# A change to a kernel

A Trainium2 kernel in Tile. Each change is traced through the code before it is run; then its result is given, and at the end why.

## The inputs

From the reference program:

~~~python
D_MODEL = 1024
BATCH = 1
SEQ = 1024
DEPTH = 2
N_EVEN = (DEPTH + 1) // 2
N_ODD = DEPTH // 2
CHUNK = 64
EPS = 1e-6
RET_HEADS = 4
RET_DV = D_MODEL // 2 // RET_HEADS
RET_DK = RET_DV
ROPE_BASE = 10000.0
GLA_HEADS = 4
GLA_DV = D_MODEL // 2 // GLA_HEADS
GLA_DK = GLA_DV // 2
GLA_RANK = 16
GLA_TAU = 16.0
AB_SIZES = (RET_HEADS * RET_DK, RET_HEADS * RET_DK, RET_HEADS * RET_DV, RET_HEADS * RET_DV,
            GLA_HEADS * GLA_DK, GLA_HEADS * GLA_DK, GLA_HEADS * GLA_DV, GLA_HEADS * GLA_DV,
            GLA_RANK)
AB_IN = sum(AB_SIZES)
HGRN_DK = 128
HGRN_HEADS = D_MODEL // HGRN_DK
HGRN_DV = D_MODEL // HGRN_HEADS
C_IN = 4 * D_MODEL
D_FF = ((8 * D_MODEL // 3 + 255) // 256) * 256
N_EXPERTS = 8
TOP_K = 2
EXPERT_FF = 7 * D_MODEL // 2
OUT_SCALE = (2 * DEPTH) ** -0.5
kernel_name = "hybrid_retnet_gla_hgrn2_moe_trunk"
_drawn_inputs = setup_inputs
def setup_inputs(seed: int = 0) -> dict:
    key = jax.random.key(seed)
    ks = jax.random.split(key, 24)
    f32 = jnp.float32
    def nrm(k, shape, scale):
        return jax.random.normal(k, shape, f32) * scale
    def gain(k, shape):
        return 1.0 + 0.02 * jax.random.normal(k, shape, f32)
    ds = D_MODEL ** -0.5
    return {
        "x": nrm(ks[0], (BATCH, SEQ, D_MODEL), 1.0),
        "positions": jnp.broadcast_to(jnp.arange(SEQ, dtype=jnp.int32), (BATCH, SEQ)),
        "norm_mix_g": gain(ks[1], (DEPTH, D_MODEL)),
        "norm_ffn_g": gain(ks[2], (DEPTH, D_MODEL)),
        "final_norm_g": gain(ks[3], (D_MODEL,)),
        "ab_w_in": nrm(ks[4], (N_EVEN, D_MODEL, AB_IN), ds),
        "gla_w_a2": nrm(ks[5], (N_EVEN, GLA_RANK, GLA_HEADS * GLA_DK), GLA_RANK ** -0.5),
        "gla_b_a2": nrm(ks[6], (N_EVEN, GLA_HEADS * GLA_DK), 0.1),
        "ret_norm_g": gain(ks[7], (N_EVEN, RET_DV)),
        "gla_norm_g": gain(ks[8], (N_EVEN, GLA_DV)),
        "ab_w_out": nrm(ks[9], (N_EVEN, D_MODEL, D_MODEL), ds * OUT_SCALE),
        "ffn_w_gate": nrm(ks[10], (N_EVEN, D_MODEL, D_FF), ds),
        "ffn_w_up": nrm(ks[11], (N_EVEN, D_MODEL, D_FF), ds),
        "ffn_w_down": nrm(ks[12], (N_EVEN, D_FF, D_MODEL), D_FF ** -0.5 * OUT_SCALE),
        "hgrn_lb_logits": nrm(ks[13], (DEPTH, HGRN_HEADS * HGRN_DK), 0.1),
        "c_w_in": nrm(ks[14], (N_ODD, D_MODEL, C_IN), ds),
        "hgrn_norm_g": gain(ks[15], (N_ODD, HGRN_DV)),
        "c_w_out": nrm(ks[16], (N_ODD, D_MODEL, D_MODEL), ds * OUT_SCALE),
        "moe_router": nrm(ks[17], (N_ODD, D_MODEL, N_EXPERTS), ds),
        "moe_w_gate": nrm(ks[18], (N_ODD, N_EXPERTS, D_MODEL, EXPERT_FF), ds),
        "moe_w_up": nrm(ks[19], (N_ODD, N_EXPERTS, D_MODEL, EXPERT_FF), ds),
        "moe_w_down": nrm(ks[20], (N_ODD, N_EXPERTS, EXPERT_FF, D_MODEL), EXPERT_FF ** -0.5 * OUT_SCALE),
    }
def setup_inputs(seed=0):
    import zlib
    import numpy as np
    out = dict(_drawn_inputs(seed))
    spreads = {}
    factors = {'norm_mix_g': 2.733,
     'final_norm_g': 8.992,
     'gla_b_a2': 3.401,
     'ret_norm_g': 22.076,
     'gla_norm_g': 22.535,
     'hgrn_lb_logits': 6.533,
     'hgrn_norm_g': 26.876,
     'norm_ffn_g': 8.0}
    for name, (base, spread) in spreads.items():
        noise = np.random.default_rng([zlib.crc32(name.encode()), seed]).standard_normal(out[name].shape)
        drawn = base * np.exp(spread * noise) if base else spread * noise
        out[name] = __import__('jax').numpy.asarray(drawn.astype(out[name].dtype))
    for name, factor in factors.items():
        out[name] = (out[name] * factor).astype(out[name].dtype)
    return out
~~~

## The kernel

This version passes the check below. Parts that the changes do not touch are left out, as marked.

~~~python
import math
from contextlib import ExitStack, contextmanager
import numpy as np
import concourse.bass as bass
import concourse.tile as tile
from concourse import mybir
from concourse.masks import make_identity
F32 = mybir.dt.float32
F32R = mybir.dt.float32r
I32 = mybir.dt.int32
U32 = mybir.dt.uint32
U8 = mybir.dt.uint8
AF = mybir.ActivationFunctionType
OP = mybir.AluOpType
PSUM = bass.MemoryType.PSUM
T = 1024
D = 1024
HT = 512
P = 128
KB = D // P
D_FF = 2816
E_FF = 3584
N_EXP = 8
CAP = 288
TR = 96
CAPS = (256, 288, 284, 280, 272, 264, 256, 256)
BASE = [sum(CAPS[:r]) for r in range(N_EXP + 1)]
N_MAIN = BASE[N_EXP]
# ... lines 29 to 31 left out
I_MORE = N_EXP * CAP
# ... lines 33 to 37 left out
BUFS = {"s": 2, "row": 2, "vg": 4, "xr": 3, "hn": 4, "mxl": 2}
C_DEC, C_QDEC, C_KDEC, C_INV, C_BEF, C_MASK = 0, 512, 1024, 1028, 1029, 1157
N_MASK = P + 64 * 7
def shape_constants():
# ... lines 42 to 48 left out
    lg = np.log1p(-np.exp2(-5.0 - np.arange(4, dtype=np.float64)))
    rel = j[None, :] - j[:, None]
    dec = np.where(rel[:, None, :] >= 0, np.exp(np.maximum(rel, 0)[:, None, :] * lg[None, :, None]), 0.0)
    qdec = np.tile(np.exp((j[None, :] + 1.0) * lg[:, None]).reshape(1, -1), (P, 1))
    kdec = np.exp((127.0 - j)[:, None] * lg[None, :])
# ... lines 54 to 58 left out
    cdec = [float(np.exp(P * v)) for v in lg]
    return np.ascontiguousarray(f32), cdec
class Trunk:
    def __init__(self, tc, ins, consts, scratch, out):
# ... lines 63 to 66 left out
        self.hold = ()
# ... lines 68 to 73 left out
    def t(self, pool, shape, tag, bufs=None, dt=F32):
        return pool.tile(shape, dt, name=self.nm(tag), tag=tag, bufs=bufs or BUFS.get(tag))
    def pj(self, shape):
        return self.t(self.pp, shape, "pj")
    def dn(self, shape):
        return self.t(self.pp, shape, "dn")
    def defer(self, ticks, f, *a):
        self.late.append([ticks, f, a])
# ... lines 82 to 88 left out
                f(*a)
    def flush(self):
        while self.late:
            self.tick()
# ... lines 93 to 106 stand in the diff
                behind.enter_context(self.tc.issue_after(ins.ins))
            act = nc.scalar.activation(hi, st, AF.Copy)
# ... lines 109 to 117 stand in the diff
        mm(ps, l[0], r[1], start=False, stop=False)
        self.last_mm = mm(ps, l[1], r[0], start=False, stop=stop)
    def fm(self, pc, banks, xs):
        for u in range(2):
            for b in range(2):
                for n, x in enumerate(xs):
                    for k in range(4):
                        w = [a[:, k, b * P:(b + 1) * P] for a in pc[u]]
                        self.mm3(banks[b][n], w, [a[:, 4 * u + k, :] for a in x],
                                 u == 0 and k == 0, u == 1 and k == 3)
    def tm(self, ps, x, t, pc, order=None):
        rows = KB // len(pc)
        order = order or range(KB)
        for k in order:
            s = slice(t * P, (t + 1) * P)
            self.mm3(ps, [a[:, k, s] for a in x], [a[:, k % rows, :] for a in pc[k // rows]],
                     k == order[0], k == order[-1])
    def rstd(self, ss, n, parts=P):
# ... lines 136 to 141 stand in the diff
        nc = self.nc
        hn = self.t(pool, [P, D], tag)[:parts]
        ss = self.t(self.cp, [P, 1], "ss1", 4)[:parts]
        nc.scalar.activation(hn, h, AF.Square, scale=1.0 / 32.0, accum_out=ss)
        r = self.rstd(ss, 1, parts)
        nc.vector.scalar_tensor_tensor(hn, h, r, gain[:parts], op0=OP.mult, op1=OP.mult)
        return hn
    def rows_to_fm(self, ptile, rows, dst, t, blocks=((0, 4, 1.0), (4, 4, 1.0))):
        nc = self.nc
        for b, n, gain in blocks:
            ps = ptile([P, 4, P])[:, :n, :]
            for k in range(n):
                nc.tensor.transpose(ps[:, k, :], rows[:, (b + k) * P:(b + k + 1) * P], self.ident)
            hi, lo = (a[:, b:b + n, t * P:(t + 1) * P] for a in dst)
            nc.scalar.activation(hi, ps, AF.Copy, scale=gain)
            nc.vector.scalar_tensor_tensor(lo, ps, gain, hi.bitcast(F32), op0=OP.mult, op1=OP.subtract)
    def half(self):
        return tuple(self.t(self.hnp, [P, KB, HT], t, 2, F32R) for t in ("xhi", "xlo"))
# ... lines 160 to 163 left out
    def build(self, upto=9):
        nc, tc = self.nc, self.tc
        with ExitStack() as ctx:
            self.cp = cp = ctx.enter_context(self.pool("consts"))
            wp = ctx.enter_context(self.pool("w"))
            self.pp = ctx.enter_context(self.pool("ps", 4, True))
            self.wps, self.wn = [(wp, 2, 4)], 0
            self.ident = cp.tile([P, P], F32, name="ident")
            make_identity(nc, self.ident)
            self.mhalf = cp.tile([P, 4], F32, name="mhalf")
            nc.gpsimd.memset(self.mhalf, -0.5)
            with self.pool("hnp") as self.hnp:
# ... lines 176 to 182 left out
                pc = self.ffn(x)
                if upto < 3:
                    return
                self.rp = ctx.enter_context(self.pool("route", side="right"))
                with self.mix_pool(1):
                    oT = self.mix_c(x, pc)
# ... lines 189 to 193 left out
    def small_loads(self):
        nc, cp, i = self.nc, self.cp, self.i
        self.hgain = cp.tile([P, 3], F32, name="hgain")
        for n, k in enumerate(("ret_norm_g", "gla_norm_g", "hgrn_norm_g")):
# ... lines 198 to 201 left out
        nc, cp, lgt = self.nc, self.cp, self.lgt
# ... lines 203 to 234 left out
    def proj_fm(self, w, c0, x, evac):
        pc = self.piece(w, c0)
        banks = [[self.pj([P, HT]) for _ in range(2)] for _ in range(2)]
        self.fm(pc, banks, x)
        evac(banks)
    def proj_tm(self, w, c0, x, dst, func, pc=None):
        pc = pc or self.piece(w, c0)
        for t in range(8):
            ps = self.pj([P, 256])
            self.tm(ps, x[t // 4], t % 4, pc)
# ... lines 245 to 249 left out
    def scores_gated(self, units):
        nc = self.nc
        def rows():
# ... lines 253 to 255 left out
        def mask(a, n, shape):
            m = self.mk[:, a:a + n]
            return m[:, None, :].to_broadcast([P] + shape) if len(shape) == 2 else \
                m.rearrange("p (b i) -> p b i", i=shape[2])[:, None, :, :].to_broadcast([P] + shape)
        for u in units:
            u["t"], u["o"] = u["f"], 0
        for u, Q, p0, p1, _ in rows():
            for n in range(2):
                src = Q[p0:p1, :T].rearrange("p (c n b i u) -> p n c b i u", n=2, c=4, i=2, u=2)[:, n, :, :, :, 1]
                dst = Q[p0:p1, T:].rearrange("p (c b n i) -> p n c b i", n=2, b=32, i=2)[:, n]
                nc.gpsimd.tensor_copy(dst, src)
            q, f = (a[p0:p1, :T].rearrange("p (b i) -> p i b", i=2) for a in (Q, u["f"]))
            nc.vector.tensor_tensor(q[:, 1], q[:, 1], f[:, 1], op=OP.mult)
        for u, Q, _, _, A in rows():
            for hb in range(2):
                ps = self.dn([P, 4, P])
                for c4 in range(4):
                    c = 4 * hb + c4
                    nc.tensor.matmul(ps[:, c4, :], self.ck(u["K"], c), self.ck(Q, c), start=True, stop=True)
# ... lines 275 to 281 stand in the diff
                    for hb in range(2):
                        ps = self.dn([P, 4, 2, 32, 2])
                        for c4 in range(4):
                            c = 4 * hb + c4
                            q = self.ck(Q, c)
                            to = T + (c // 2) * P + 2 * (c % 2) - (c * P + 2)
                            q = bass.AP(tensor=q.tensor, offset=q.offset + 2, ap=[q.ap[0], [to, 2], [4, 32], [1, 2]])
# ... lines 289 to 294 left out
            elif n:
                for u in units:
                    h = len(u["Q"])
                    for hb in range(h):
# ... lines 299 to 301 left out
                        for c in cs:
                            nc.tensor.matmul(ps[:M, c - cs[0]], u["K"][:, c * P:c * P + M], Qv[:, :, c, :, 1, :],
                                             start=True, stop=True)
                        for i, (_, _, _, a) in enumerate(u["Q"]):
                            Av = self.A[a].rearrange("p c (b t i) -> p c b t i", t=2, i=s)[:M, cs[0]:cs[-1] + 1, :, 1, :]
                            nc.vector.copy_predicated(Av, mask(m0, 64, [len(cs), nb, s])[:M], ps[:M, :, i])
            for u in units:
                blocks = T // (2 * s)
                tv = u["t"].rearrange("p (b t) -> p b t", t=2)
                for Q, p0, p1, _ in u["Q"]:
# ... lines 312 to 316 left out
                    nc.vector.tensor_tensor(Qv, Qv, tv[p0:p1, :, 0:1].to_broadcast([p1 - p0, blocks, s]), op=OP.mult)
                Kv = u["K"].rearrange("p (b t i) -> p b t i", t=2, i=s)[:, :, 0, :]
                nc.vector.tensor_tensor(Kv, Kv, tv[:, :, 1:2].to_broadcast([P, blocks, s]), op=OP.mult)
# ... lines 320 to 323 left out
    def keys_to_rows(self, src, scale=1.0):
        nc = self.nc
        dst = self.t(self.ap, [P, 8, P], "kt", 1 + self.layer)
        for hb in range(2):
            ps = self.dn([P, 4, P])
            for c in range(4):
                nc.tensor.transpose(ps[:, c, :], self.ck(src, 4 * hb + c), self.ident)
# ... lines 331 to 348 left out
    def heads_out(self, heads, V, G, sink):
        nc, ap = self.nc, self.ap
        for hb in range(2):
            ost = self.t(ap, [P, 4, 256], "row", 1 + self.layer)
            for a, (A, inter) in enumerate(heads):
# ... lines 354 to 356 left out
                for c4 in range(4):
# ... lines 358 to 360 left out
                    for n, (l, r) in enumerate(it):
# ... lines 362 to 365 left out
                r = self.rstd(ss, 4)
# ... lines 367 to 369 left out
            sink(hb, ost)
    def to_dram(self, col):
        od = self.s["o"].rearrange("(t p) d -> p t d", p=P)
        def sink(hb, ost):
            self.nc.gpsimd.dma_start(od[:, 4 * hb:4 * hb + 4, col:col + 256], ost)
        return sink
# ... lines 376 to 383 left out
    def to_halves(self, oT, k0, gain):
        nc = self.nc
        def sink(hb, ost):
            for b in range(2):
                ps = self.dn([P, 4, P])
                for t in range(4):
                    nc.tensor.transpose(ps[:, t, :], ost[:, t, b * P:(b + 1) * P], self.ident)
                hi, lo = (a[:, k0 + b, :].rearrange("p (t i) -> p t i", t=4) for a in oT[hb])
                nc.scalar.activation(hi, ps, AF.Copy, scale=gain)
                nc.vector.scalar_tensor_tensor(lo, ps, gain, hi.bitcast(F32), op0=OP.mult, op1=OP.subtract)
        return sink
    def ab_consts(self):
        nc, ap, cp = self.nc, self.ap, self.cp
# ... lines 397 to 403 left out
    def mix_ab(self, x):
        nc, tc, ap = self.nc, self.tc, self.ap
        w = self.i["ab_w_in"][0]
        for t in range(8):
            if t == 2:
                pc = self.piece(w, 3328, 272, 2)
# ... lines 410 to 413 left out
            hn = self.norm_rows(ap, "s", h, g)
            self.rows_to_fm(self.dn, hn, x[t // 4], t % 4)
        G = self.vg()
        bt = ap.tile([P, 8, 16], F32, name="bt")
        for t in range(8):
            ps = self.pj([P, 272])
            self.tm(ps, x[t // 4], t % 4, pc)
# ... lines 421 to 499 left out
        for pr in range(2):
            Q, K = self.qq(), [self.qk() for _ in range(2)]
            Q = [Q[:, a, :T] for a in range(2)]
# ... lines 503 to 514 left out
            for a in range(2):
# ... lines 516 to 524 left out
                nc.vector.tensor_tensor(q3, q3, qdec[:, hd:hd + 1, :].to_broadcast([P, 8, P]), op=OP.mult)
# ... lines 526 to 540 left out
    def rotary_tables(self, inv):
# ... lines 542 to 547 left out
        for hf in range(2):
            nc.sync.dma_start(ri[64 * hf:64 * hf + 64, :],
                                bass.AP(tensor=pos.tensor, offset=pos.offset + hf * HT, ap=[[0, 64], [1, HT]]))
# ... lines 551 to 565 left out
        for off, dst, r in ((0.0, sin, r), (math.pi / 2, cos, nh)):
# ... lines 567 to 576 left out
            for hf in range(2):
                for a in range(2):
                    src = nl if a and not off else r
                    nc.sync.dma_start(dst[64 * a:64 * a + 64, hf * HT:(hf + 1) * HT], src[64 * hf:64 * hf + 64, :])
        return cos, sin
    def mix_c(self, x, pc):
# ... lines 583 to 585 left out
        for pr in range(4):
            def vgp(which, pc=None):
                t = self.vg()
                self.proj_tm(w, (2048, 3072)[which] + 256 * pr, x, t, (AF.Copy, AF.Silu)[which], pc)
                return t
            if pr == 0:
                V = vgp(0, pc)
# ... lines 593 to 595 left out
            us = [dict(QQ=QQ[:, a:a + 1], Q=[(QQ[:, a], 0, P, a)], K=self.qk(), f=self.qk(),
                       T=self.t(ap, [P, HT], "tt", 2)) for a in range(2)]
# ... lines 598 to 629 left out
    def outproj(self, w, src, oT, w2, pairs, done):
        nc = self.nc
        wv = w.rearrange("(k p) c -> p k c", p=P)
        wu = [[None] * 4 for _ in range(2)]
        for i, k in enumerate(pairs):
            for n in range(2):
                wu[n][k] = self.unit(wv[:, 2 * k:2 * k + 2, n * HT:(n + 1) * HT], self.wps[0] if i < 2 else w2)
        order = [2 * k + b for k in pairs for b in range(2)]
        for t in range(8):
            h = self.t(self.op, [P, D], "h", 6)
            nc.sync.dma_start(h, src[t * P:(t + 1) * P, :])
# ... lines 641 to 646 left out
            self.defer(1, done, h, t)
    def outproj_ab(self, oT, w2):
        nc = self.nc
        g = self.gain_rows(self.op, "gain", self.i["norm_ffn_g"][0])
        x = [None, None]
        def place(hn, t):
            if t % 4 == 0:
                x[t // 4] = self.half()
            self.rows_to_fm(self.dn, hn, x[t // 4], t % 4)
        def done(h, t):
            nc.gpsimd.dma_start(self.s["h0"][t * P:(t + 1) * P, :], h)
            hn = self.norm_rows(self.op, "hn", h, g)
            self.defer(max(1, 4 * (t // 4) + 3 - t), place, hn, t)
# ... lines 660 to 662 left out
    def outproj_c(self, oT, w2):
        nc = self.nc
        g = self.gain_rows(self.op, "gain", self.i["norm_ffn_g"][1])
        with self.tc.issue_after(self.last_pow.ins), self.tc.issue_after(self.mark[1].ins):
# ... lines 667 to 675 stand in the diff
    def ffn(self, x):
        nc, i = self.nc, self.i
        wg, wu, wd = (i[k][0] for k in ("ffn_w_gate", "ffn_w_up", "ffn_w_down"))
        wd = wd.rearrange("(f p) c -> p f c", p=P)
        NF2 = D_FF // 256
        with self.pool("ffn") as fp:
            g = self.gain_rows(fp, "gain", i["norm_mix_g"][1])
            def finish(h, dst, t):
                hn = self.norm_rows(fp, "hn", h, g)
                self.rows_to_fm(self.dn, hn, dst, t)
            for hf in range(2):
                hid = []
                for f2 in range(NF2):
                    ht = self.t(fp, [P, 2, HT], "hid", NF2)
                    banks = []
                    for w in (wg, wu):
                        bk = [[self.pj([P, HT])] for _ in range(2)]
                        self.fm(self.piece(w, 256 * f2), bk, [x[hf]])
                        banks.append(bk)
# ... lines 695 to 697 left out
                    hid.append(ht)
# ... lines 699 to 706 left out
                acc = [(self.dn if n > 3 else self.pj)([P, HT]) for n in range(8)]
                for f2 in range(NF2):
                    hh, hl = (self.t(fp, [P, 2, HT], t, 2, F32R) for t in ("hh", "hl"))
                    nc.scalar.activation(hh, hid[f2], AF.Copy)
                    nc.vector.tensor_tensor(hl, hid[f2], hh.bitcast(F32), op=OP.subtract)
                    for b in range(2):
                        f = 2 * f2 + b
                        wt = self.unit(wd[:, f:f + 1, :])
                        for u in range(4):
                            for n in range(2):
                                self.mm3(acc[2 * u + n], [a[:, b, u * P:(u + 1) * P] for a in (hh, hl)],
                                         [a[:, 0, n * HT:(n + 1) * HT] for a in wt], f == 0, f == 2 * NF2 - 1)
                    self.tick()
                if hf:
                    pc = self.piece(i["c_w_in"][0], 2048)
                for u in range(4):
                    r0 = hf * HT + u * P
                    for n in range(2):
                        hc = hs[u][:, n * HT:(n + 1) * HT]
                        nc.vector.tensor_tensor(hc, hc, acc[2 * u + n], op=OP.add)
                    nc.gpsimd.dma_start(self.s["h1"][r0:r0 + P, :], hs[u])
                    self.defer(1 + u, finish, hs[u], x[hf], u)
            self.flush()
        return pc
    def router_setup(self):
        nc, cp = self.nc, self.rp
# ... lines 733 to 738 stand in the diff
        nc.vector.memset(r["ones"], 1.0)
        self.iota8 = cp.tile([P, N_EXP], F32, name="iota8")
        nc.gpsimd.iota(self.iota8, pattern=[[1, N_EXP]], base=0, channel_multiplier=0,
                       allow_small_or_imprecise_dtypes=True)
# ... lines 743 to 747 left out
        r["cum"] = cp.tile([P, N_EXP], F32, name="cum")
        nc.vector.memset(r["cum"], 0.0)
        self.rows = cp.tile([P, 8, 2], I32, name="rows")
        self.pick = cp.tile([P, 3, 8, 2], F32, name="pick")
        z = cp.tile([P, N_IDX // P], I32, name="zidx")
# ... lines 753 to 765 stand in the diff
                nc.vector.tensor_copy(hT[:, 4 * b:4 * b + 4, :], ps)
# ... lines 767 to 772 stand in the diff
        lg, mx, oh1, oh2, oh, pos, jk = (s[:, 8 * n:8 * n + 8] for n in range(7))
# ... lines 774 to 780 stand in the diff
        nc.vector.tensor_copy(ef, ix[:, 0:2])
        nc.vector.tensor_scalar(oh1, self.iota8, ef[:, 0:1], None, op0=OP.is_equal)
        nc.vector.tensor_scalar(oh2, self.iota8, ef[:, 1:2], None, op0=OP.is_equal)
        nc.vector.tensor_tensor(oh, oh1, oh2, op=OP.add)
        nc.tensor.matmul(ps[:, 1, :], r["before"], oh, start=True, stop=False)
        nc.tensor.matmul(ps[:, 1, :], r["ones"], r["cum"], start=False, stop=True)
        nc.vector.tensor_copy(pos, ps[:, 1, :])
        nc.vector.tensor_tensor(r["cum"], r["cum"], oh, op=OP.add)
        for n, o in enumerate((oh1, oh2)):
            nc.vector.scalar_tensor_tensor(jk, o, 1.0, pos, op0=OP.mult, op1=OP.mult, accum_out=pp[:, n:n + 1])
        nc.vector.scalar_tensor_tensor(sp, ef, float(CAP), pp, op0=OP.mult, op1=OP.add)
        nc.vector.tensor_scalar(ov, pp, float(CAP), None, op0=OP.is_ge)
        self.where(self.rows[:, t, :], ov, self.spare[:, t, :], sp)
        for n in range(2):
            st = nc.gpsimd.indirect_dma_start(
                out=self.s["idx"], out_offset=bass.IndirectOffsetOnAxis(ap=self.rows[:, t, n:n + 1], axis=0),
                in_=self.tok[:, t:t + 1], in_offset=None)
            self.unordered(st, self.scat, "every pick has its own row")
# ... lines 799 to 802 left out
    def where(self, out, cond, a, b):
        nc = self.nc
        w = self.t(self.rp, [P] + list(b.shape)[1:], f"wh{len(b.shape)}", 2)[:b.shape[0]]
# ... lines 806 to 808 left out
    def first_expert(self):
        nc, cp, r = self.nc, self.rp, self.r
        ps = self.dn([P, N_EXP])
        nc.tensor.matmul(ps, r["ones"], r["cum"], start=True, stop=True)
        s = cp.tile([P, 3, N_EXP], F32, name="few")
        key, mx, self.head = (s[:, n, :] for n in range(3))
        ix = cp.tile([P, N_EXP], U32, name="fewix")
        nc.vector.scalar_tensor_tensor(key, ps, -8.0, self.iota8, op0=OP.mult, op1=OP.subtract)
        nc.vector.max(mx, key)
        nc.vector.max_index(ix, mx, key)
        self.order1 = cp.tile([1, 1], I32, name="order1")
        nc.vector.tensor_copy(self.order1, ix[0:1, 0:1])
        nc.vector.tensor_copy(key[:, 0:1], ix[:, 0:1])
        nc.vector.tensor_scalar(self.head, self.iota8, key[:, 0:1], HEAD, op0=OP.is_equal, op1=OP.mult)
        self.e1 = self.load_index(self.order1)
    def load_index(self, ap):
        return self.nc.values_load(ap, engines={mybir.EngineType.SP}, min_val=0, max_val=N_EXP - 1,
                                   skip_runtime_bounds_check_because=WHY)
    def rank(self):
        nc, cp, r = self.nc, self.rp, self.r
        ps = self.dn([P, N_EXP])
        nc.tensor.matmul(ps, r["ones"], r["cum"], start=True, stop=True)
        s = cp.tile([P, 7, N_EXP], F32, name="rank")
        key, srt, order, xt, run, one, th = (s[:, n, :] for n in range(7))
        self.srt, self.order, self.xt, self.run, self.one = srt, order, xt, run, one
        nc.vector.scalar_tensor_tensor(key, ps, 8.0, self.iota8, op0=OP.mult, op1=OP.subtract)
        nc.vector.tensor_tensor(key, key, self.head, op=OP.add)
        nc.vector.max(srt, key)
        ix = cp.tile([P, N_EXP], U32, name="rankix")
        nc.vector.max_index(ix, srt, key)
        nc.vector.tensor_copy(order, ix)
        self.ordn = cp.tile([1, N_EXP], I32, name="ordn")
        nc.vector.tensor_copy(self.ordn, ix[0:1, :])
# ... lines 842 to 848 left out
        for n in range(1, N_EXP):
            nc.vector.tensor_scalar(w, ef, order[:, n:n + 1], float(n), op0=OP.is_equal, op1=OP.mult)
            nc.vector.tensor_tensor(rk, rk, w, op=OP.add)
        for n in range(N_EXP):
# ... lines 853 to 870 left out
        for m in range(MAX_MORE):
            for n in range(N_EXP):
# ... lines 873 to 877 left out
        self.xn = cp.tile([1, N_EXP], I32, name="xn")
        nc.vector.tensor_copy(self.xn, run[0:1, :])
    def route_end(self):
        nc, cp, r = self.nc, self.rp, self.r
# ... lines 882 to 891 left out
    def expert_weights(self, e):
        return [self.i[k][0, bass.ds(e, 1)].rearrange("o a b -> (o a) b")
                for k in ("moe_w_gate", "moe_w_up", "moe_w_down")]
    @contextmanager
    def expert_pool(self):
        with self.pool("mx") as self.mp, self.pool("w2") as w2:
            wps = self.wps
            self.wps = [wps[0], wps[0], (w2, 2, 2)]
            yield
            self.wps = wps
    def moe(self):
        nc, tc = self.nc, self.tc
# ... lines 904 to 921 stand in the diff
        with tc.If(nx > 0):
            with self.expert_pool():
                self.further_tiles(nx)
            self.combine()
    def whole_expert(self, idx0, row0, cap, e):
        w = self.expert_weights(e)
        x = self.tokens(idx0, cap)
        self.down(self.gate_up(x, w), w, self.store_rows(row0), now=True)
    def tokens(self, idx0, cap):
        nc, mp = self.nc, self.mp
        xh, xl = (self.t(mp, [P, KB, CAP], t, 2, F32R)[:, :, :cap] for t in ("mxh", "mxl"))
        tr = P if cap <= 2 * P else TR
        cuts = [(a, min(tr, cap - a)) for a in range(0, cap, tr)]
        nr = len(cuts)
        ix = self.t(mp, [P, 3], "ix", 2, I32)
        nc.sync.dma_start(ix[:tr, :nr], self.s["idx"][bass.ds(idx0, nr * tr), :].rearrange("(j p) o -> p (j o)", p=tr))
        ixs = []
# ... lines 939 to 946 stand in the diff
                    nc.tensor.transpose(ps[:, k, :], xr[:, (4 * b + k) * P:(4 * b + k + 1) * P], self.ident[:n, :n])
                hi = xh[:, 4 * b:4 * b + 4, a:a + n]
# ... lines 949 to 964 stand in the diff
                t = self.t(mp, [P, CAP], "sl", 3)[:, :cap]
                nc.scalar.activation(t, banks[0][b][0], AF.Silu)
                nc.vector.tensor_tensor(t, t, banks[1][b][0], op=OP.mult)
                act = nc.scalar.activation(hh[:, f, :], t, AF.Copy)
                dve = nc.vector.tensor_tensor(hl[:, f, :], t, hh[:, f, :].bitcast(F32), op=OP.subtract)
            self.mark = act, dve
            self.tick()
        return hh, hl, x[2]
    def down(self, hid, w, sink, now=False):
        nc, mp = self.nc, self.mp
        NF = E_FF // P
        cap = hid[0].shape[2]
        cuts = [c[:2] for c in hid[2]]
        wd = w[2].rearrange("(f p) c -> p f c", p=P)
        if len(cuts) <= 2:
            for ch in range(2):
# ... lines 981 to 989 stand in the diff
                for j, (a, n) in enumerate(cuts):
# ... lines 991 to 997 stand in the diff
        def rows(ch, yT):
            for j, (a, n) in enumerate(cuts):
                ps = self.pj([P, 4, P])[:n]
                for d in range(4):
                    nc.tensor.transpose(ps[:, d, :], yT[:, d, a:a + n], self.ident)
                sink(ch, j, a, n, ps.rearrange("p d c -> p (d c)"))
        copies = ()
        for ch in range(2):
            acc = [self.dn([P, CAP])[:, :cap] for _ in range(4)]
            for fg in range(NF // 2):
                self.hold = copies if fg else ()
                wt = self.unit(wd[:, 2 * fg:2 * fg + 2, ch * HT:(ch + 1) * HT])
                self.hold = ()
                for b in range(2):
                    f = 2 * fg + b
                    for d in range(4):
                        self.mm3(acc[d], [a[:, b, d * P:(d + 1) * P] for a in wt], [a[:, f, :] for a in hid[:2]],
# ... lines 1015 to 1017 left out
            copies = [nc.scalar.activation(yT[:, d, :], acc[d], AF.Copy) if d % 2 else
                      nc.vector.tensor_copy(yT[:, d, :], acc[d]) for d in range(4)]
            if now and ch:
                rows(ch, yT)
            else:
                self.defer(2, rows, ch, yT)
        if now:
            self.flush()
    def store_rows(self, row0):
        def sink(ch, j, a, n, ps):
# ... lines 1028 to 1030 left out
            nc.gpsimd.dma_start(self.s["ys"][bass.ds(row0 + a, n), ch * HT:(ch + 1) * HT], y)
        return sink
    def precombine_later(self, bound):
        nc, mp, cp = self.nc, self.mp, self.rp
        self.fgain = self.gain_rows(mp, "gain", self.i["final_norm_g"])
# ... lines 1036 to 1041 left out
        def load(t):
            a = self.t(mp, [P, KB * CAP], "mxh", 2)
            b = self.t(mp, [P, KB * CAP], "mxl", 2)
            h, ys, o = a[:, :D], (a[:, D:2 * D], b[:, :D]), b[:, D:2 * D]
            nc.sync.dma_start(h, self.s["h2"][t * P:(t + 1) * P, :])
            for n in range(2):
                nc.gpsimd.indirect_dma_start(out=ys[n], out_offset=None, in_=self.s["ys"][:bound, :],
                                             in_offset=bass.IndirectOffsetOnAxis(ap=rc[:, t, n:n + 1], axis=0))
            self.defer(1 if t < 5 else 5, add, t, h, ys, o)
        def add(t, h, ys, o):
            act, dve = self.mark
            with self.tc.issue_after(dve.ins), self.tc.issue_after(act.ins):
                for n in range(2):
                    nc.vector.scalar_tensor_tensor(h, ys[n], gm[:, t, n:n + 1], h, op0=OP.mult, op1=OP.add)
                nc.gpsimd.dma_start(self.s["acc"][t * P:(t + 1) * P, :], h)
                ss = self.t(cp, [P, 1], "ss1", 4)
# ... lines 1058 to 1064 stand in the diff
        acc, gs, dst, sums, done = [], [], [], [], []
        out = self.out[0]
        slot = cp.tile([P, 3], F32, name="slot")
        nc.gpsimd.iota(slot, pattern=[[8 * ixs[0][1], 3]], base=0, channel_multiplier=8,
                       allow_small_or_imprecise_dtypes=True)
        def add(ch, j, n, ps):
            a = acc[j][:, ch * HT:(ch + 1) * HT]
            o = self.t(mp, [P, HT], "y", 3)[:n, :]
            nc.vector.scalar_tensor_tensor(a, ps, gs[j], a, op0=OP.mult, op1=OP.add)
            nc.scalar.activation(o, a, AF.Square, scale=1.0 / 32.0, accum_out=sums[j][:, ch:ch + 1])
            return a
        def sink(ch, j, _, rows, ps):
            gain = self.fgain[:rows, ch * HT:(ch + 1) * HT]
            if ch == 0:
                a = self.t(mp, [P, D], "xr", 3)[:rows, :]
                off = bass.IndirectOffsetOnAxis(ap=ixs[j][2], axis=0)
                nc.gpsimd.indirect_dma_start(out=a, out_offset=None, in_=self.s["acc"], in_offset=off)
                eg = self.t(cp, [P, 4], "egr", 3)[:rows, :]
                nc.gpsimd.indirect_dma_start(out=eg, out_offset=None, in_=self.s["eg"], in_offset=off)
                g = self.t(cp, [P, 4], "gr", 3)[:rows, :]
# ... lines 1085 to 1088 left out
                nc.vector.tensor_tensor(g[:, 3:4], slot[:rows, j:j + 1], self.srt[:rows, e:e + 1], op=OP.is_ge)
                d = self.t(cp, [P, 1], "dst", 3, I32)[:rows, :]
                nc.vector.tensor_copy(g[:, 0:1], ixs[j][2])
                nc.vector.scalar_tensor_tensor(d, g[:, 3:4], 4.0 * T, g[:, 0:1], op0=OP.mult, op1=OP.add)
                acc.append(a)
                gs.append(g[:, 2:3])
                dst.append(d)
                sums.append(self.t(cp, [P, 3], "sums", 3)[:rows, :])
                a = add(ch, j, rows, ps)
                nc.vector.tensor_tensor(a, a, gain, op=OP.mult)
                return
            a = add(ch, j, rows, ps)
            ss = sums[j]
            nc.gpsimd.tensor_tensor(ss[:, 2:3], ss[:, 0:1], ss[:, 1:2], op=OP.add)
            r = self.rstd(ss[:, 2:3], 1, rows)
            nc.scalar.activation(acc[j][:, :HT], acc[j][:, :HT], AF.Copy, scale=r)
            nc.vector.scalar_tensor_tensor(a, a, r, gain, op0=OP.mult, op1=OP.mult)
            st = nc.gpsimd.indirect_dma_start(
                out=out, out_offset=bass.IndirectOffsetOnAxis(ap=dst[j][:, :1], axis=0), in_=acc[j], in_offset=None,
                bounds_check=T - 1, oob_is_err=False)
            self.unordered(st, done, "a token has one row in an expert")
        return sink
    def further_tiles(self, nx):
        nc, tc = self.nc, self.tc
        last = N_EXP - 1
        e = self.load_index(self.ordn[0:1, last:last + 1])
        self.whole_expert(e * CAP, BASE[last], CAPS[last], e)
        with self.pool("ft") as fp:
            base = fp.tile([P, N_EXP], F32, name="xbase")
# ... lines 1118 to 1120 left out
            for n in range(N_EXP):
# ... lines 1122 to 1125 left out
            rows = self.rows.rearrange("p t n -> p (t n)")
            self.where(rows, self.ov, w, self.rowf.rearrange("p t n -> p (t n)"))
# ... lines 1128 to 1131 left out
            for t in range(8):
                for n in range(2):
                    st = nc.gpsimd.indirect_dma_start(
                        out=self.s["idx"], out_offset=bass.IndirectOffsetOnAxis(ap=dst[:, 2 * t + n:2 * t + n + 1], axis=0),
                        in_=self.tok[:, t:t + 1], in_offset=None)
                    self.unordered(st, sc, "every pick has its own row")
# ... lines 1138 to 1143 left out
            s = fp.tile([1, 3, N_EXP], F32, name="xef")
# ... lines 1145 to 1149 left out
            for n in range(N_EXP):
# ... lines 1151 to 1154 left out
            with tc.For_i(0, nx, 1) as n:
                e = nc.values_load(xe[0:1, bass.ds(n, 1)], min_val=0, max_val=N_EXP - 1,
                                   skip_runtime_bounds_check_because=WHY)
                self.whole_expert(n * CAP + I_MORE, n * CAP + N_MAIN, CAP, e)
    def combine(self):
        nc = self.nc
        with self.pool("fin") as fp:
            g = self.gain_rows(fp, "gain", self.i["final_norm_g"])
            for t in range(8):
                h = self.t(fp, [P, D], "h", 4)
                nc.sync.dma_start(h, self.s["h2"][t * P:(t + 1) * P, :])
                for n in range(2):
                    y = self.t(fp, [P, D], "yg", 4)
                    nc.gpsimd.indirect_dma_start(
                        out=y, out_offset=None, in_=self.s["ys"],
                        in_offset=bass.IndirectOffsetOnAxis(ap=self.rows[:, t, n:n + 1], axis=0))
                    nc.vector.scalar_tensor_tensor(h, y, self.gate[:, t, n:n + 1], h, op0=OP.mult, op1=OP.add)
                o = self.norm_rows(fp, "hn", h, g)
# ... lines 1173 to 1175 left out
SCRATCH = {"o": ([T, D], F32), "h0": ([T, D], F32), "h1": ([T, D], F32), "h2": ([T, D], F32), "hn2": ([T, D], F32),
           "acc": ([T, D], F32), "eg": ([T, 4], F32), "idx": ([N_IDX, 1], I32), "ys": ([N_ROWS, D], F32)}
_INS = ['x', 'positions', 'norm_mix_g', 'norm_ffn_g', 'final_norm_g', 'ab_w_in', 'gla_w_a2', 'gla_b_a2', 'ret_norm_g',
        'gla_norm_g', 'ab_w_out', 'ffn_w_gate', 'ffn_w_up', 'ffn_w_down', 'hgrn_lb_logits', 'c_w_in', 'hgrn_norm_g',
        'c_w_out', 'moe_router', 'moe_w_gate', 'moe_w_up', 'moe_w_down']
def kernel(**inputs):
# ... lines 1182 to 1186 left out
    for name, a in [(n, np.ascontiguousarray(inputs[n])) for n in _INS] + [("f32c", f32c)]:
        arrays[f"in_{name}_dram"] = a
        ins[name] = nc.dram_tensor(f"in_{name}_dram", a.shape, mybir.dt.from_np(a.dtype), kind="ExternalInput").ap()
# ... lines 1190 to 1195 left out
~~~

## The check

Each version is built for the chip and then run in the instruction-level simulator with its race detector on. The run must end, and the outputs must be finite and agree with the reference within bounds. A version can fail by a data race, a semaphore race, a deadlock, NaN or inf, wrong values, a read of memory that it has not written, or a refusal by the build. The simulator fills memory that was never written with NaN and refuses most reads of bytes that still belong to an earlier tile. Tile gives a tile its slot at its first write; tiles of one tag take their slots in the order in which the code first writes them, while other ready work may be reordered; a deadlock over slots is found when the kernel is built.

## Change 1, to the kernel above

~~~diff
--- before.py
+++ after.py
@@ -93,14 +93,18 @@
     def bcast_rows(self, ap, n, parts=P):
         return bass.AP(tensor=ap.tensor, offset=ap.offset, ap=[[0, parts], [1, n]])
     def unit(self, src, pool=None):
-        nc = self.nc
+        return self.split(*self.load(src, pool))
+    def load(self, src, pool=None):
         if pool is None:
             pool = self.wps[self.wn % len(self.wps)]
             self.wn += 1
         wp, nst, nhl = pool
-        shape = [P, src.shape[1], src.shape[2]]
-        st = self.t(wp if nst else self.wps[0][0], shape, "wst", nst or self.wps[0][1])
-        nc.sync.dma_start(st, src)
+        st = self.t(wp if nst else self.wps[0][0], [P, src.shape[1], src.shape[2]], "wst", nst or self.wps[0][1])
+        self.nc.sync.dma_start(st, src)
+        return st, wp, nhl
+    def split(self, st, wp, nhl):
+        nc = self.nc
+        shape = list(st.shape)
         hi, lo = (self.t(wp, shape, t, nhl, F32R) for t in ("whi", "wlo"))
         with ExitStack() as behind:
             for ins in self.hold:
@@ -109,9 +113,9 @@
             dve = nc.vector.tensor_tensor(lo, st, hi.bitcast(F32), op=OP.subtract)
         self.mark = act, dve
         return hi, lo
-    def piece(self, w, c0, n=256, rows=4):
+    def piece(self, w, c0, n=256, rows=4, unit=None):
         wv = w.rearrange("(k p) c -> p k c", p=P)
-        return [self.unit(wv[:, k:k + rows, c0:c0 + n]) for k in range(0, KB, rows)]
+        return [(unit or self.unit)(wv[:, k:k + rows, c0:c0 + n]) for k in range(0, KB, rows)]
     def mm3(self, ps, l, r, start, stop):
         mm = self.nc.tensor.matmul
         mm(ps, l[0], r[0], start=start, stop=False)
@@ -136,6 +140,7 @@
         nc = self.nc
         r = self.t(self.cp, [P, 4], "rstd", 6)[:parts, :n]
         nc.gpsimd.tensor_scalar(r, ss, 1.0, EPS, op0=OP.mult, op1=OP.add)
+        self.last_rstd = r
         self.last_pow = nc.gpsimd.tensor_tensor(r, r, self.mhalf[:parts, :n], op=OP.pow)
         return r
     def norm_rows(self, pool, tag, h, gain, parts=P):
@@ -275,7 +280,7 @@
                 nc.vector.copy_predicated(A[:, 4 * hb:4 * hb + 4, :], mask(0, P, [4, P]), ps)
         for n, s in enumerate(LEVELS):
             nb = 64 // s
-            M = P - s if s >= 32 else P
+            M = P - s
             m0 = P + 64 * n
             if n == 1:
                 for u, Q, _, _, A in rows():
@@ -667,9 +672,10 @@
             self.router_setup()
         def done(h, t):
             nc.gpsimd.dma_start(self.s["h2"][t * P:(t + 1) * P, :], h)
+            ps = self.logits(h)
             hn = self.norm_rows(self.op, "hn", h, g)
             nc.gpsimd.dma_start(self.s["hn2"][t * P:(t + 1) * P, :], hn)
-            self.route(hn, t)
+            self.route(ps, self.last_rstd, t)
         self.outproj(self.i["c_w_out"][0], self.s["h1"], oT, w2, (0, 1, 2, 3), done)
         self.flush()
         self.route_end()
@@ -733,6 +739,9 @@
         r = self.r = {}
         r["w"] = cp.tile([P, KB, N_EXP], F32, name="wr")
         nc.gpsimd.dma_start(r["w"], self.i["moe_router"][0].rearrange("(k p) e -> p k e", p=P))
+        gain = cp.tile([P, KB], F32, name="wrg")
+        nc.gpsimd.dma_start(gain, self.i["norm_ffn_g"][1].rearrange("(k p) -> p k", p=P))
+        nc.gpsimd.tensor_tensor(r["w"], r["w"], gain[:, :, None].to_broadcast([P, KB, N_EXP]), op=OP.mult)
         r["before"] = cp.tile([P, P], F32, name="before")
         nc.gpsimd.dma_start(r["before"], self.c["f32"][:, C_BEF:C_BEF + P])
         r["ones"] = cp.tile([P, P], F32, name="ones")
@@ -753,13 +762,13 @@
         nc.gpsimd.memset(z, 0)
         nc.gpsimd.dma_start(self.s["idx"].rearrange("(p n) o -> p (n o)", p=P), z)
         self.scat = []
-    def route(self, hn, t):
-        nc, tc, r, cp = self.nc, self.tc, self.r, self.rp
+    def logits(self, h):
+        nc, r = self.nc, self.r
         hT = self.t(self.op, [P, KB, P], "kt", 2)
         for b in range(2):
             ps = self.dn([P, 4, P])
             for k in range(4):
-                nc.tensor.transpose(ps[:, k, :], hn[:, (4 * b + k) * P:(4 * b + k + 1) * P], self.ident)
+                nc.tensor.transpose(ps[:, k, :], h[:, (4 * b + k) * P:(4 * b + k + 1) * P], self.ident)
             if b:
                 nc.scalar.activation(hT[:, 4 * b:4 * b + 4, :], ps, AF.Copy)
             else:
@@ -767,6 +776,9 @@
         ps = self.dn([P, 2, N_EXP])
         for k in range(KB):
             nc.tensor.matmul(ps[:, 0, :], hT[:, k, :], r["w"][:, k, :], start=k == 0, stop=k == KB - 1)
+        return ps
+    def route(self, ps, rstd, t):
+        nc, tc, r, cp = self.nc, self.tc, self.r, self.rp
         if t == TILES_SEEN:
             self.first_expert()
         s = self.t(cp, [P, 80], "rs", 2)
@@ -774,7 +786,7 @@
         sp, ov = (s[:, 64 + 2 * n:66 + 2 * n] for n in range(2))
         top, ef, pp = (self.pick[:, n, t, :] for n in range(3))
         ix = self.t(cp, [P, 8], "rix", 2, U32)
-        nc.vector.tensor_copy(lg, ps[:, 0, :])
+        nc.vector.tensor_scalar(lg, ps[:, 0, :], rstd, None, op0=OP.mult)
         nc.vector.max(mx, lg)
         nc.vector.max_index(ix, mx, lg)
         nc.vector.tensor_copy(top, mx[:, 0:2])
@@ -904,18 +916,23 @@
         last = N_EXP - 1
         with self.expert_pool():
             e = self.e1
+            w = self.expert_weights(e)
+            pcs = [self.piece(a, 0, unit=self.load) for a in w[:2]]
             x = self.tokens(e * CAP, CAPS[0])
+            self.hold = (self.gathered,)
+            pcs = [[self.split(*u) for u in pc] for pc in pcs]
+            self.hold = ()
             self.defer(2, self.rank)
             for r in range(N_EXP):
-                w = self.expert_weights(e)
                 if r == last:
                     self.precombine_later(BASE[last])
-                hid = self.gate_up(x, w)
+                hid = self.gate_up(x, w, pcs)
                 ix = x[2]
                 if r < last:
                     e = self.load_index(self.ordn[0:1, r + 1:r + 2])
                     x = self.tokens(e * CAP, CAPS[r + 1])
                     self.down(hid, w, self.store_rows(BASE[r]))
+                    w, pcs = self.expert_weights(e), None
                 else:
                     self.down(hid, w, self.last_rows(ix, last), now=True)
         nx = nc.values_load(self.xn[0:1, 7:8], min_val=0, max_val=N_X, skip_runtime_bounds_check_because=WHY)
@@ -939,8 +956,9 @@
         for j, (a, n) in enumerate(cuts):
             ixs.append((a, n, ix[:n, j:j + 1]))
             xr = self.t(mp, [P, D], "xr", 3)[:n, :]
-            nc.gpsimd.indirect_dma_start(out=xr, out_offset=None, in_=self.s["hn2"],
-                                         in_offset=bass.IndirectOffsetOnAxis(ap=ix[:n, j:j + 1], axis=0))
+            self.gathered = nc.gpsimd.indirect_dma_start(
+                out=xr, out_offset=None, in_=self.s["hn2"],
+                in_offset=bass.IndirectOffsetOnAxis(ap=ix[:n, j:j + 1], axis=0))
             for b in range(2):
                 ps = self.pj([P, 4, P])[:, :, :n]
                 for k in range(4):
@@ -949,16 +967,16 @@
                 nc.scalar.activation(hi, ps, AF.Copy)
                 nc.vector.tensor_tensor(xl[:, 4 * b:4 * b + 4, a:a + n], ps, hi.bitcast(F32), op=OP.subtract)
         return xh, xl, ixs
-    def gate_up(self, x, w):
+    def gate_up(self, x, w, pcs=None):
         nc, mp = self.nc, self.mp
         NF = E_FF // P
         cap = x[0].shape[2]
         hh, hl = (self.t(mp, [P, NF, CAP], t, 1, F32R)[:, :, :cap] for t in ("mhh", "mhl"))
         for f2 in range(NF // 2):
             banks = []
-            for wm in w[:2]:
+            for n, wm in enumerate(w[:2]):
                 bk = [[self.pj([P, CAP])[:, :cap]] for _ in range(2)]
-                self.fm(self.piece(wm, 256 * f2), bk, [x[:2]])
+                self.fm(pcs[n] if pcs and not f2 else self.piece(wm, 256 * f2), bk, [x[:2]])
                 banks.append(bk)
             for b in range(2):
                 f = 2 * f2 + b
@@ -981,9 +999,9 @@
                 acc = [self.dn([P, HT])[:n] for _, n in cuts]
                 for fg in range(NF // 2):
                     wt = self.unit(wd[:, 2 * fg:2 * fg + 2, ch * HT:(ch + 1) * HT])
-                    for j, (a, n) in enumerate(cuts):
-                        for b in range(2):
-                            f = 2 * fg + b
+                    for b in range(2):
+                        f = 2 * fg + b
+                        for j, (a, n) in enumerate(cuts):
                             self.mm3(acc[j], [x[:, f, a:a + n] for x in hid[:2]], [x[:, b, :] for x in wt],
                                      f == 0, f == NF - 1)
                     self.tick()
@@ -991,7 +1009,7 @@
                     if now and ch:
                         sink(ch, j, a, n, acc[j])
                     else:
-                        self.defer(3, sink, ch, j, a, n, acc[j])
+                        self.defer(3 if now else 1, sink, ch, j, a, n, acc[j])
             if now:
                 self.flush()
             return
@@ -1058,7 +1076,7 @@
                 nc.scalar.activation(o, h, AF.Square, scale=1.0 / 32.0, accum_out=ss)
                 nc.vector.scalar_tensor_tensor(o, h, self.rstd(ss, 1), self.fgain, op0=OP.mult, op1=OP.mult)
             nc.gpsimd.dma_start(self.out[0, t * P:(t + 1) * P, :], o)
-        for t, n in enumerate((3, 5, 7, 9, 11, 13, 18, 25)):
+        for t, n in enumerate((3, 5, 7, 9, 11, 13, 18, 23)):
             self.defer(n, load, t)
     def last_rows(self, ixs, e):
         nc, mp, cp = self.nc, self.mp, self.rp
~~~

### Trace

1. Hunks in order.
 - `unit` becomes `load` (tag "wst", SP DMA) plus `split` (tags "whi", "wlo"); `piece` gains `unit=`.
 - `rstd` stores `self.last_rstd`.
 - `M = P - s` at every level (the "dn" banks, rows of `A`).
 - `done` calls `self.logits(h)` first, then `norm_rows`, then `route(ps, self.last_rstd, t)`.
 - `router_setup`: new tile "wrg" [128, 8], a DMA, an in-place Pool multiply on `r["w"]`.
 - `route`: the logit copy becomes a multiply by `rstd`.
 - `moe`: four loads before `tokens`, splits after it under `self.hold`; `w` moves.
 - `tokens` stores `self.gathered`; `gate_up` takes `pcs`.
 - `down`: loops b and j swapped; sink delay 3 becomes 1 unless `now`.
 - Precombine: last load at tick 23, not 25.

2. `load`/`split` for ordinary callers. `unit` returns `self.split(*self.load(src, pool))`; `load` returns `st, wp, nhl`, the three arguments of `split`. The shape comes from `st.shape`, equal to `[P, src.shape[1], src.shape[2]]`. The order is still DMA, activation, subtract. Same behaviour.

3. `M = P - s`. The n==1 branch has 32 blocks of two pairs, so s = 2 there, and n = 0 is s = 1, with no matmul in the loop. At level s the queries are the `1` half of each 2s block and the keys the `0` half. The last key used in a chunk is row P-s-1: for s = 16 that is 111, and M = 112 covers rows 0 to 111. Rows 112 to 127 are second-half rows, not keys at this level, so the mask has nothing there. Does any read exceed the written rows? In the printed branch the matmul writes `ps[:M, ...]` from `c * P:c * P + M`, and `copy_predicated` reads `ps[:M, :, i]`, with `mask(...)[:M]` and `Av` cut by `[:M]`. All start at partition 0. Each matmul has `start=True, stop=True`, so nothing accumulates on the quadrant's inactive rows, which the Trainium skill's PSUM page warns about. The s = 2 branch's matmul and copy are left out; whether they use M (126) cannot be seen. If they use it consistently, the same argument holds.

4. Router algebra. Before: logits = (h·r·g) @ W. Now `r["w"]` becomes W·g and `lg = ps * rstd`, the same product. `g` in `outproj_c` is `norm_ffn_g[1]`, and "wrg" loads the same row. Index check: "(k p) -> p k" puts feature 128k+p at [p, k], as `r["w"]` has "(k p) e -> p k e", and block k of hT holds features 128k to 128k+127. Matches.

5. Operand legality. `nc.gpsimd.tensor_tensor(r["w"], r["w"], gain...)` is all SBUF, so Pool's lack of PSUM access does not matter. Both inputs are written by DMAs before it in the code, under those names, and Tile orders them. `tensor_scalar(lg, ps[:, 0, :], rstd, ...)` has one PSUM tensor and one [128, 1] SBUF pointer scalar; the Trainium skill's Vector page allows a [P, 1] scalar, and only one PSUM tensor is present.

6. Is `last_rstd` the right tile? `norm_rows` runs just before `route` inside `done`, and `self.last_rstd = r` is the handle that the pow then writes in place. The read in `route` is traced after the pow, so it sees the finished value. The tag has 6 slots and the reader follows at once. Closed. Only rounding of logits changes, by about 1e-6 relative, so a changed top-2 pick would need a near tie among 1024 tokens.

7. "dn" banks in `done`. `logits` takes two transpose tiles and then `ps`; `norm_rows` takes none; `first_expert` takes one more. The sequence of "dn" tiles is the same as before. `h` is only read, and `norm_rows` writes `hn`, not `h`.

8. The prefetch. `pcs = [self.piece(a, 0, unit=self.load) ...]` traces four loads with no split between. `wps` is `[wps[0], wps[0], (w2, 2, 2)]` and "wst" has 2 slots in each of the two pools. With `wn % 3` equal to 0 the pools are wp, wp, w2, wp; with 1: wp, w2, wp, wp; with 2: w2, wp, wp, w2. In two of three phases a third "wst" of wp needs a slot while two are held. Is it a deadlock? The slot is given at the first write. The third load waits for the first's release, which needs the first `split`. That split needs its own load and a "whi"/"wlo" slot: wp has 4 for at most three splits, w2 has 2 for at most two, and earlier holders are traced before.

9. Does the first split depend on anything behind the third load on SP? `self.hold = (self.gathered,)` concerns a gather on the Pool queue, and `issue_after` adds edges only from instructions on that instruction's engine; the split's are on ScalarE and VectorE, so no edge results. Even if one did, the gather needs only the `ix` load on SP, which is a different tag and ready work that may go ahead of the blocked load. Nothing in `tokens` reads the four weight tiles. So gather, split, release, third load: a chain, not a cycle.

10. Order of use. `pcs[0]` is gate and `pcs[1]` up, two units each, as `fm` indexes `pc[u]` with u = 0, 1. `gate_up` takes them only at f2 = 0 and builds `256 * f2` pieces for f2 = 1 to 13. After `down` in r = 0, `w, pcs = self.expert_weights(e), None`, so r = 1 loads its own with the new e. `down(hid, w, ...)` runs before that assignment and keeps the old expert's w_down. At r = 7 `w` comes from the end of r = 6. `whole_expert` defaults to `pcs=None`.

11. `down` loop swap. `acc[j]` are separate "dn" tiles, hence separate banks, so interleaving groups cannot clear each other's bits. Each still gets f = 0 first with start and f = 27 last with stop.

12. Sink delay. Two cuts occur only for caps of 256: ranks 0, 6 and 7. For rank 0, ch 0 sinks run at the first tick of ch 1: four "dn" tiles are in use at most, then two are released earlier than before. The ch 1 sinks run at the first tick of rank 1's `gate_up`; `rank`, deferred by 2 from the start, ran much earlier. For rank 6 the ch 1 sinks write `ys` at tick 1 of the last expert, and the first precombine load is at tick 3, so writes still precede reads in the code.

13. Tick 23. Load 7 at 23 defers `add` by 5 to 28. The ticks are 14 in `gate_up` and 14 in ch 0, so 28 is the last tick of ch 0. The last expert's ch 0 sinks are deferred 3 after that, and gather `acc` after `add` 7 wrote it. Slots of "mxh": x of the last expert is finished at 14; load 5 at 13, add at 18; load 6 at 18, add at 23; load 7 at 23 takes tile 5's slot, released at 18. At most two are live. `mark` holds instructions already traced, so the edges point backwards.

14. Space grows by 32 bytes of data per partition for "wrg", before padding; the total cannot be formed, as pools are left out.

15. Weighing: no fault found. The riskiest new access is the third "wst" load before any split; it closes because `split` of the first needs only its own `st` and free "whi" slots. The residual risk is the unseen s = 2 branch with M = 126. The forecast is a pass.

Verdict before the run: it passes the check (chance of passing: 82 in 100).

### Result

The version passed the check.

## Why change 1 passed

A near version produced NaN or inf:

~~~text
NonfiniteError: scr_ys has 13824 nan elements, 10.546875% of the runs that the gather moves
~~~

From that version to this one (the hunks that bear on the fault; 15 others are left out):

~~~diff
--- before.py
+++ after.py
@@ -992,5 +1010,5 @@
                         sink(ch, j, a, n, acc[j])
                     else:
-                        self.defer(5, sink, ch, j, a, n, acc[j])
+                        self.defer(3 if now else 1, sink, ch, j, a, n, acc[j])
             if now:
                 self.flush()
@@ -1059,5 +1077,5 @@
                 nc.vector.scalar_tensor_tensor(o, h, self.rstd(ss, 1), self.fgain, op0=OP.mult, op1=OP.mult)
             nc.gpsimd.dma_start(self.out[0, t * P:(t + 1) * P, :], o)
-        for t, n in enumerate((3, 5, 7, 9, 11, 13, 18, 25)):
+        for t, n in enumerate((3, 5, 7, 9, 11, 13, 18, 23)):
             self.defer(n, load, t)
     def last_rows(self, ixs, e):
~~~

The riskiest place is the order in which `ys` is written and gathered. `precombine_later` defers `load(0)` by 3 ticks, and it gathers from `self.s["ys"][:bound, :]`, which includes the rows of rank 6. Rank 6 has cap 256, so `down` takes the two-cut path, and its `ch` 1 sinks are still pending when the last expert starts. `defer(3 if now else 1, sink, ch, j, a, n, acc[j])` runs them at tick 1 of that expert, two ticks before the gather is written. Tile orders accesses as the code traces them, so the store must be traced first.

The near version had `defer(5, sink, ch, j, a, n, acc[j])`: the sinks came at tick 5, after the gathers of `load(0)` at tick 3. The message's numbers fit: 13824 = 27 × 512, the missing second half of 27 rows, and 13824 / (128 × 1024) = 10.546875%, one gather of 128 rows. That it is a gather of tile 0 is likely; the message names no pair. The other rows carried no NaN.

In the kernel before the change, a delay of 3 tied with `load(0)`. There the sinks stood earlier in `self.late`; the loop in `tick` that would serve them first is left out. The deciding rule comes from the code and the message.

On a chip. No chip run of this version is shown, and a pass in the simulator leaves that open.

The trace in hindsight. The forecast was right. Step 12 decided it: the `ch` 1 sinks of rank 6 come at tick 1 and the first precombine load at tick 3. Recounted, the two-cut ranks are 0, 6 and 7, the last `add` falls at 23 + 5 = 28, and the last expert's `ch` 0 sinks at 28 + 3 = 31. Step 3 rested on the left-out s = 2 branch and on `LEVELS`, which is not printed; steps 12 and 13 rested on `tick`, whose body is left out. The result settles, for the build and simulator, the doubts over M = 126 and over the prefetch's "wst" slots.

To carry over. When a change alters the delay of a deferred store, count ticks across the end of the stage to the first deferred read of the same DRAM rows, since Tile can order a read only behind writes traced before it.
